# A change to a kernel

A Trainium2 kernel in Tile. Each change is traced through the code before it is run; then its result is given, and at the end why.

## The inputs

From the reference program:

~~~python
D_MODEL = 1024
BATCH = 1
SEQ = 256
DEPTH = 2
GRID_W = 64
CTX_LEN = 256
N_MOD = 9
D_FF = 2816
RMS_EPS = 1e-6
NEG_INF = -1e30
GLA_HEADS = 4
GLA_DK = 128
GLA_DV = 256
GLA_LR = 16
GLA_TAU = 16.0
GLA_CHUNK = 64
NAT_HEADS = 16
NAT_HD = 64
WIN_R = 8
WIN_C = 16
GQA_HEADS = 8
GQA_KV_HEADS = 2
GQA_HD = 128
Q_BLOCK = 128
ROPE_BASE = 10000.0
N_BRANCH = 3
BRANCH_W = GLA_HEADS * GLA_DV
IN_SPLITS = (
    GLA_HEADS * GLA_DK,
    GLA_HEADS * GLA_DK,
    GLA_HEADS * GLA_DV,
    GLA_HEADS * GLA_DV,
    2 * GLA_LR,
    NAT_HEADS * NAT_HD,
    NAT_HEADS * NAT_HD,
    NAT_HEADS * NAT_HD,
    GQA_HEADS * GQA_HD,
    GQA_KV_HEADS * GQA_HD,
    GQA_KV_HEADS * GQA_HD,
    D_MODEL, D_MODEL, D_MODEL,
)
IN_WIDTH = sum(IN_SPLITS)
kernel_name = 'hybrid_gla_natten_gqa_macaron_dit'
_drawn_inputs = setup_inputs
def setup_inputs(seed: int = 0) -> dict:
    key = jax.random.key(seed)
    ks = jax.random.split(key, 20)
    f32 = jnp.float32
    def dense(k, shape, fan_in):
        return jax.random.normal(k, shape, f32) * fan_in ** -0.5
    def gain(k, shape):
        return 1.0 + 0.1 * jax.random.normal(k, shape, f32)
    return {
        'x': jax.random.normal(ks[0], (BATCH, SEQ, D_MODEL), f32),
        'c': jax.random.normal(ks[1], (BATCH, D_MODEL), f32),
        'ctx': jax.random.normal(ks[2], (BATCH, CTX_LEN, D_MODEL), f32),
        'c_ctx': jax.random.normal(ks[3], (D_MODEL,), f32),
        'w_mod': dense(ks[4], (DEPTH, D_MODEL, N_MOD * D_MODEL), D_MODEL),
        'b_mod': 0.01 * jax.random.normal(ks[5], (DEPTH, N_MOD * D_MODEL), f32),
        'norm_g': gain(ks[6], (DEPTH, 3, D_MODEL)),
        'ffn_w_in': dense(ks[7], (DEPTH, 2, D_MODEL, 2 * D_FF), D_MODEL),
        'ffn_w_out': dense(ks[8], (DEPTH, 2, D_FF, D_MODEL), D_FF),
        'w_in': dense(ks[9], (DEPTH, D_MODEL, IN_WIDTH), D_MODEL),
        'gla_fg_w2': dense(ks[10], (DEPTH, 2, GLA_LR, GLA_HEADS * GLA_DK), GLA_LR),
        'gla_fg_b': 0.1 * jax.random.normal(ks[11], (DEPTH, 2, GLA_HEADS * GLA_DK), f32),
        'gla_norm_g': gain(ks[12], (DEPTH, GLA_DV)),
        'nat_q_norm': gain(ks[13], (DEPTH, NAT_HD)),
        'nat_k_norm': gain(ks[14], (DEPTH, NAT_HD)),
        'nat_rpb': 0.2 * jax.random.normal(ks[15], (DEPTH, NAT_HEADS, 2 * WIN_R - 1, 2 * WIN_C - 1), f32),
        'gqa_q_norm': gain(ks[16], (DEPTH, GQA_HD)),
        'gqa_k_norm': gain(ks[17], (DEPTH, GQA_HD)),
        'w_branch': dense(ks[18], (DEPTH, N_BRANCH, BRANCH_W, D_MODEL), BRANCH_W),
        'w_out': dense(ks[19], (DEPTH, D_MODEL, D_MODEL), D_MODEL),
    }
def setup_inputs(seed=0):
    import zlib
    import numpy as np
    out = dict(_drawn_inputs(seed))
    spreads = {}
    factors = {'nat_q_norm': 8.0, 'nat_k_norm': 8.0, 'nat_rpb': 8.0, 'gqa_q_norm': 8.0, 'gqa_k_norm': 8.0}
    for name, (base, spread) in spreads.items():
        noise = np.random.default_rng([zlib.crc32(name.encode()), seed]).standard_normal(out[name].shape)
        drawn = base * np.exp(spread * noise) if base else spread * noise
        out[name] = jnp.asarray(drawn.astype(out[name].dtype))
    for name, factor in factors.items():
        out[name] = (out[name] * factor).astype(out[name].dtype)
    return out
~~~

## The kernel

This version passes the check below. Parts that the changes do not touch are left out, as marked.

~~~python
from contextlib import ExitStack
import numpy as np
import concourse.bacc as bacc
import concourse.bass as bass
import concourse.tile as tile
from concourse import mybir
from concourse._compat import with_exitstack
from concourse.bass_utils import run_bass_kernel_spmd
F32 = mybir.dt.float32
F32R = mybir.dt.float32r
I32 = mybir.dt.int32
AF = mybir.ActivationFunctionType
ALU = mybir.AluOpType
AX = mybir.AxisListType
P = 128
D = 1024
KT = D // P
LAT = 256
CTX = 256
NT = LAT + CTX
TT = NT // P
DEPTH = 2
D_FF = 2816
NH = D_FF // P
GRID_W = 64
WIN_C = 16
EPS = 1e-6
NEG_INF = -1e30
C_GQ, C_GK, C_GV, C_GG, C_FG = 0, 512, 1024, 2048, 3072
# ... lines 30 to 36 stand in the diff
LANES = 2
# ... lines 38 to 44 stand in the diff
    def __init__(self):
        self.t = {"PE": 0.0, "DVE": 0.0, "ACT": 0.0, "POOL": 0.0, "DMA": 0.0}
        self.written = {}
        self.read = {}
# ... lines 49 to 51 left out
        self.last = 0.0
# ... lines 53 to 56 left out
    def extent(ap):
        steps = list(ap.ap)
# ... lines 59 to 68 left out
    def ready(self, ap):
# ... lines 70 to 73 left out
    def need(self, ins, outs):
        return max([self.ready(x) for x in ins] + [self.floor.get(x.name, 0.0) for x in outs] + [0.0])
# ... lines 76 to 92 left out
    def took(self, engine, name, ins, outs):
        n = max([x.free_size() for x in ins + outs] + [1])
        if engine == "PE":
            return 0.11 if name == "transpose" else self.matmul(ins, outs[0])
        if engine == "ACT":
            return 0.18 + n / 1200 + (0.2 if len(outs) > 1 else 0.0)
# ... lines 99 to 105 stand in the diff
        self.t[engine] = end
        self.last = end
        for x in ins:
# ... lines 109 to 116 left out
def operands(name, args, kw):
    aps = [x for x in args if isinstance(x, bass.AP)]
    outs = [kw["out"]] if "out" in kw else [aps.pop(0)]
    if name == "tensor_tensor_reduce":
        outs.append(aps[-1])
    ins = aps + [x for k, x in kw.items() if k not in ("out", "accum_out") and isinstance(x, bass.AP)]
    if kw.get("accum_out") is not None:
        outs.append(kw["accum_out"])
    return ins, outs
class Engine:
    def __init__(self, prog, key, engine):
        self.prog, self.key, self.engine = prog, key, engine
    def __getattr__(self, name):
        real = getattr(self.engine, name)
        def call(*args, **kw):
            if name == "dma_start":
                self.prog.clock.dma(args[0])
            elif any(isinstance(x, bass.AP) for x in args):
                ins, outs = operands(name, args, kw)
                self.prog.clock.emit(self.key, name, ins, outs)
            return real(*args, **kw)
        return call
class Gated(Engine):
    def __getattr__(self, name):
        real = getattr(self.engine, name)
        prog, key = self.prog, self.key
        def call(*args, **kw):
            ins, outs = operands(name, args, kw)
            clock = prog.clock
            while not prog.force:
                need = clock.need(ins, outs)
                if key == "PE":
                    wake = need + PE_MARGIN
                else:
                    wake = need - OTHER_SLACK
                    if not prog.first:
                        wake = max(wake, clock.t[key] - QUEUE)
                if wake <= clock.now:
                    break
                yield wake
            clock.emit(key, name, ins, outs)
            return real(*args, **kw)
        return call
class Program:
    def __init__(self, nc, rpool, wpool):
        self.nc = nc
        self.rpool = rpool
        self.wpool = wpool
        self.clock = Clock()
# ... lines 166 to 177 stand in the diff
        while len(self.free) < n:
            yield None
        self.free.sort()
        self.floors = [self.free.pop(0) for _ in range(n)]
    def release(self, n):
        self.free += [self.clock.last] * n
    def later(self, gen, key=None):
        if key is None:
            self.urgent.append(gen)
            return
        waiting = self.chains.setdefault(key, [])
        waiting.append(gen)
        if len(waiting) == 1:
            self.urgent.append(self._chain(waiting))
    def _chain(self, waiting):
        while waiting:
            yield from waiting[0]
            waiting.pop(0)
    def drain(self, key):
        waiting = self.chains.get(key, [])
        while waiting:
            self.round_or_stall()
    def now(self, gen):
        force, self.force = self.force, True
        try:
            while True:
                next(gen)
# ... lines 205 to 208 left out
    def until(self, there):
        while not there():
            yield None
# ... lines 212 to 222 left out
    def call(self, fn):
        self.items.append(("f", None, fn))
    def start(self, name, make, lanes=1):
        self.sides[name] = {"gens": make(), "live": [], "lanes": lanes}
    def side(self, name, make, lanes=1):
        self.call(lambda: self.start(name, make, lanes))
    def finish(self, name):
        def run():
            self.hurry = name
            while name in self.sides:
                self.round_or_stall()
            self.hurry = None
        self.call(run)
    def _resume(self, g):
        try:
            self.wakes.append(next(g))
        except StopIteration:
            return False
        return True
    def _step(self, name):
        s = self.sides[name]
        while True:
            while len(s["live"]) < s["lanes"]:
                g = next(s["gens"], None)
                if g is None:
                    break
                s["live"].append(g)
            if not s["live"]:
                del self.sides[name]
                return
            live = [g for g in list(s["live"]) if self._resume(g)]
            ended = len(live) < len(s["live"])
            s["live"] = live
            if not ended:
                return
    def round(self):
# ... lines 259 to 275 stand in the diff
        self.clock.t["PE"] = max(self.clock.now + 0.01, min(wakes))
    def tick(self, weight=0.0):
        self.round()
    def run(self):
# ... lines 280 to 282 left out
        def load(n):
            while state["loaded"] < min(len(specs), n):
                j = state["loaded"]
                src, a, b = specs[j][:3]
                raw = self.rpool.tile([P, a, b], F32, name="w_raw", tag="r", padded_shape=[P, 1024 // b, b])
                old = raws.get(j - RAW_BUFS)
                if old is not None:
                    self.clock.floor[raw.name] = self.clock.read.get(old.name, 0.0)
                self.clock.dma(raw)
                self.nc.sync.dma_start(raw, src)
                raws[j] = raw
                state["loaded"] += 1
        def splitter():
            for j, (src, a, b, do, halves) in enumerate(specs):
                while j > state["ci"] + SPLIT_AHEAD or (j >= SPLIT_BUFS and j - SPLIT_BUFS not in ended):
                    yield None
                load(j + 1)
# ... lines 300 to 311 left out
        self.load = load
# ... lines 313 to 325 left out
        self.round = round_with_splits
        for kind, _, fn in self.items:
# ... lines 328 to 346 left out
def tile_backbone(ctx: ExitStack, tc: tile.TileContext, I: dict, out: bass.AP):
# ... lines 348 to 350 left out
    lay = ctx.enter_context(tc.tile_pool(name="lay", bufs=1))
    sml = ctx.enter_context(tc.tile_pool(name="sml", bufs=4))
    slot = ctx.enter_context(tc.tile_pool(name="slot", bufs=SLOTS))
    upool = ctx.enter_context(tc.tile_pool(name="upool", bufs=16))
    rpool = ctx.enter_context(tc.tile_pool(name="rpool", bufs=RAW_BUFS))
# ... lines 356 to 359 left out
    prog = Program(nc, rpool, wpool)
# ... lines 361 to 365 left out
    prog.gact, prog.ggp = gact, ggp
    def S(name):
        return slot.tile([P, 512], F32, name=name, tag="s")
    def SS(name, n):
        if 2 * n <= 512:
            t = S(name)
            return t[:, :n], t[:, n : 2 * n]
        return S(name)[:, :n], S(name)[:, :n]
# ... lines 374 to 390 left out
        yield from gpe.matmul(o, a, b, start=start, stop=stop)
# ... lines 392 to 415 left out
        yield from gdve.tensor_tensor(r32(lo), src, hi, op=ALU.subtract)
    def rsqrt(src, n, scale):
# ... lines 418 to 421 left out
        yield from gdve.tensor_scalar(v, src, scale, EPS, op0=ALU.mult, op1=ALU.add)
        yield from gdve.tensor_scalar(s.bitcast(I32), v.bitcast(I32), 1, None, op0=ALU.logical_shift_right)
        yield from gdve.tensor_scalar(y.bitcast(I32), s.bitcast(I32), -1, 0x5F3759DF, op0=ALU.mult, op1=ALU.add)
        yield from gdve.tensor_scalar(v, v, -0.5, None, op0=ALU.mult)
        for _ in range(3):
            yield from gdve.tensor_tensor(a, y, y, op=ALU.mult)
            yield from gdve.tensor_tensor(a, a, v, op=ALU.mult)
            yield from gdve.scalar_tensor_tensor(y, a, 1.5, y, op0=ALU.add, op1=ALU.mult)
        return y
    ident = cst.tile([P, P], F32, name="ident")
    act.dma_start(ident, I["k_ident"])
    tri = cst.tile([P, 3, P], F32, name="tri")
    gp.dma_start(tri, I["k_tri"])
    colmask = cst.tile([P, GRID_W], F32, name="colmask")
    gp.dma_start(colmask, I["k_colmask"])
    ones = cst.tile([P, P], F32, name="ones")
# ... lines 438 to 444 stand in the diff
        act.dma_start(cs[:KT, :P], I["c"].rearrange("o (k p) -> (o k) p", p=P))
        act.dma_start(cs[KT : 2 * KT, :P], I["c_ctx"].rearrange("(k p) -> k p", p=P))
        st["cs"] = cs
        st["x_in"] = {}
        for g in range(2):
            for t in range(TT):
                src = I["x"][0, t * P : (t + 1) * P, :] if t < 2 else I["ctx"][0, (t - 2) * P : (t - 1) * P, :]
# ... lines 452 to 456 left out
        for j in range(4):
            ws = []
            for kt in range(KT):
                w = S("mod_w")
                src = I["w_mod"][0, kt * P : (kt + 1) * P, : 2 * D].rearrange("p (s n) -> p s n", s=2)
                sync.dma_start(w.rearrange("p (s n) -> p s n", s=2), src[:, :, j * 256 : (j + 1) * 256])
                ws.append(w)
            st["first_w"].append(ws)
            prog.load(2 * (j + 1) if j < 2 else 4)
    def first_mm(j, h):
        if h == 0:
            st["first_ps"] = side_bank("mod")
        for kt in range(4 * h, 4 * h + 4):
            mod_mm(st["first_ps"], kt, st["first_w"][j][kt])
        if h == 1:
            st["first_ev"] = S("mod_ev")
            dve.tensor_copy(st["first_ev"], st["first_ps"])
    def first_u(j):
# ... lines 475 to 478 left out
        dve.tensor_reduce(t, src, axis=AX.X, op=ALU.add)
        tiles = slice(2 * j, 2 * j + 2)
        bias = st["vec", 0][:, :16].rearrange("p (s k) -> p s k", s=2)[:, :, tiles].unsqueeze(3).broadcast_to([P, 2, 2, 2])
        mod = st["mod", 0][:, :16, :].rearrange("p (s k) r -> p s k r", s=2)[:, :, tiles, :]
        dve.tensor_tensor(mod, t.rearrange("p (s k) r -> p s k r", s=2), bias, op=ALU.add)
        A = prog.now(norm_scale(0, 0, 2 * j, 2 * j + 2))
        for k in range(2 * j, 2 * j + 2):
            hi, lo = r32(U("u_hi")), r32(U("u_lo"))
            ts = []
            for r in range(2):
# ... lines 489 to 493 left out
                ts.append(t)
# ... lines 495 to 538 left out
    def lead(k, r):
# ... lines 540 to 543 left out
    def load_vectors(l):
# ... lines 545 to 547 left out
        eng.dma_start(stg[0:72, :P], I["b_mod"][l].rearrange("(r p) -> r p", p=P))
        eng.dma_start(stg[72:96, :P], I["norm_g"][l].rearrange("i (r p) -> (i r) p", p=P))
        eng.dma_start(stg[96:98, :P], I["gla_norm_g"][l].rearrange("(r p) -> r p", p=P))
        for j in range(2):
            eng.dma_start(stg[98:99, j * 64 : (j + 1) * 64], I["nat_q_norm"][l : l + 1, :])
            eng.dma_start(stg[99:100, j * 64 : (j + 1) * 64], I["nat_k_norm"][l : l + 1, :])
    def turn_vectors(l):
# ... lines 555 to 557 left out
        vec = lay.tile([P, 100], F32, name=f"vec{l}")
        dve.tensor_copy(vec, pt[:, :100])
        st["vec", l] = vec
# ... lines 561 to 563 left out
        dve.tensor_scalar(half[:, 0:2], vec[:, 96:98], 0.5, None, op0=ALU.mult)
        dve.tensor_scalar(half[:, 2:3], vec[:, 98:99], 64.0**-0.5, None, op0=ALU.mult)
        st["half", l] = half
    def mod_mm(ps, kt, w):
        q = kt % 4
        mm(ps[32 * q : 32 * q + 32, :], scv[:, kt, :], w, kt < 4, kt >= 4)
# ... lines 570 to 590 stand in the diff
                    if kt == 0:
                        yield from gdve.tensor_scalar(a, ws[kt], c, None, op0=ALU.mult)
                    else:
                        yield from gdve.scalar_tensor_tensor(a, ws[kt], c, a, op0=ALU.mult, op1=ALU.add)
        yield from prog.banks(1)
        ps = side_bank("mod")
        n = 32 * len(acc)
        for q, a in reversed(list(enumerate(acc))):
            yield from gmm(ps[32 * q : 32 * q + 32, :], ones[:, :32], a, True, True)
        ev = S("mod_ev")
        yield from gact.copy(ev[:n, :], ps[:n, :])
        ps = side_bank("mod_t")
        for b in range(4):
            yield from gpe.transpose(ps[:, b * P : b * P + n], ev[:n, b * P : (b + 1) * P], ident[:n, :n])
        src = ps.rearrange("p (b q r i) -> p b q r i", b=4, q=2, r=2)
        for j, (l, g) in enumerate(blocks):
# ... lines 607 to 614 stand in the diff
            st["mod_w", b] = []
            for kt in range(KT):
                w = S("mod_w")
                sync.dma_start(w, I["w_mod"][l, kt * P : (kt + 1) * P, g * 512 : (g + 1) * 512])
                st["mod_w", b].append(w)
                yield from prog.pace(name, 3.0)
        prog.side(name, lambda: (load(b) for b in blocks))
    def norm_square(m, c):
# ... lines 623 to 629 left out
        elif m < 6:
            a = S("sq_sum")
            yield from gdve.tensor_tensor(a[:, c], st["sq"][0][:, c], q[:, c], op=ALU.add)
            st["sq"] = [a]
        elif c.start == 0:
            st["sq"].append(q)
    def norm_chain(l, i, r, n):
        mod = st["mod", l]
        w = slice(r * LAT, (r + 1) * LAT)
        if r == 0:
            st["A"] = prog.now(norm_scale(l, i, 0, KT))
            st["u"] = [(r32(U("u_hi")), r32(U("u_lo"))) for _ in range(KT)]
            st["done"] = [0, 0]
        yield from prog.banks(1)
        ps = side_bank("n_ss")
        qs = st["sq"]
        for t in range(2):
            c = slice((2 * r + t) * P, (2 * r + t + 1) * P)
            for j, q in enumerate(qs):
                yield from gmm(ps[:, 256 + t : 257 + t], q[:, c], ones[:, 0:1], j == 0, j == len(qs) - 1)
        rstd = yield from rsqrt(ps[:, 256:258], 2, 1.0 / D)
        dg = yield from norm_diag(rstd, LAT)
        rb = ps[:, :LAT]
        yield from gmm(rb, ones, dg, True, True)
        B = mod[:, 24 * i : 24 * i + 8, :]
        ts = {}
        for step in range(KT + 2):
            k = step
            if k < KT:
                ts[k] = S("n_t")[:, :LAT]
                yield from gdve.scalar_tensor_tensor(ts[k], x[k][:, w], st["A"][:, k, r : r + 1], rb, op0=ALU.mult, op1=ALU.mult)
            if step == KT - 1:
                prog.release(1)
            k = step - 1
            if 0 <= k < KT:
                hi = st["u"][k][0][:, w]
                yield from gdve.tensor_scalar(hi, ts[k], B[:, k, r : r + 1], None, op0=ALU.add)
            k = step - 2
            if k >= 0:
                hi, lo = (a[:, w] for a in st["u"][k])
                yield from gdve.scalar_tensor_tensor(lo, ts.pop(k), B[:, k, r : r + 1], hi.bitcast(F32), op0=ALU.add, op1=ALU.subtract)
                st["done"][r] = k + 1
# ... lines 672 to 678 stand in the diff
    def norm_fill(l, i, blocks):
        evs = []
        for b in blocks:
            ps = side_bank("mod")
            ws = st.pop(("mod_w", b))
            for h in range(2):
                for kt in range(4 * h, 4 * h + 4):
                    mod_mm(ps, kt, ws[kt])
# ... lines 687 to 689 left out
            evs.append((b, ev))
        def late():
            for b, ev in evs:
# ... lines 693 to 698 left out
                yield from gdve.tensor_reduce(t, src, axis=AX.X, op=ALU.add)
                l, g = b
                bias = st["vec", l][:, 4 * g : 4 * g + 4].unsqueeze(2).broadcast_to([P, 4, 2])
                yield from gdve.tensor_tensor(st["mod", l][:, 4 * g : 4 * g + 4, :], t, bias, op=ALU.add)
                prog.release(1)
        if evs:
            prog.start(("mods", l, i), lambda: iter([late()]))
# ... lines 706 to 711 left out
    def norm_scale(l, i, k0, k1):
        vec, mod = st["vec", l], st["mod", l]
        A = sml.tile([P, KT, 2], F32, name="n_A", tag="n_A")[:, : k1 - k0, :]
        g = vec[:, 72 + 8 * i + k0 : 72 + 8 * i + k1].unsqueeze(2).broadcast_to([P, k1 - k0, 2])
        sc = mod[:, 24 * i + 8 + k0 : 24 * i + 8 + k1, :]
        yield from gdve.scalar_tensor_tensor(A, sc, 1.0, g, op0=ALU.add, op1=ALU.mult)
        return A
    def norm(l, i, n, blocks):
        def run():
            if n == LAT:
                norm_start(l, i, 0, n)
            norm_fill(l, i, blocks)
# ... lines 724 to 730 stand in the diff
            def fn(w):
                if both and part == 0:
                    hold["w"] = w
                    return
                ws = [(0, hold["w"]), (1, w)] if both else [(part, w)]
                for p, _ in ws:
                    if kh == 0:
                        hold[p] = [acc_bank("up") for _ in range(2)]
                parts = [slice(r, r + LAT) for r in range(0, n, LAT)] if both else [slice(0, n)]
                order = [(kk, r) for r in range(len(parts)) for kk in range(4)]
                for kk, r in sorted(order) if lead and both else order:
                    k, c = 4 * kh + kk, parts[r]
                    if lead and both:
                        lead(k, r)
                    elif both:
                        need(r, k)
                    uh, ul = st["u"][k]
                    for p, (wh, wl) in ws:
                        for m in range(2):
                            s = slice(m * P, (m + 1) * P)
                            mm3(hold[p][m][:, c], (wh[:, kk, s], wl[:, kk, s]), (uh[:, c], ul[:, c]), k + r == 0, k == KT - 1 and c is parts[-1])
                        prog.tick(0.25 * (c.stop - c.start) / NT)
                if kh:
                    for p, _ in ws:
                        evac(mp, p)
            return fn
        def evac(mp, part):
# ... lines 758 to 770 left out
        def gates():
# ... lines 772 to 774 left out
        def update(f, c, ps):
            r = c.start // LAT
            dve.scalar_tensor_tensor(x[f][:, c], ps, hold["g"][:, f, r : r + 1], x[f][:, c], op0=ALU.mult, op1=ALU.add)
# ... lines 778 to 788 left out
            def start(w):
                for r in range(2):
                    hold["d", r] = [acc_bank("dn") for _ in range(2)]
                    part(w, *ks[0], r)
# ... lines 793 to 805 left out
        def down(fp, k0, k1, first, last, final):
            def fn(w):
                wh, wl = w
                if first:
                    hold["d"] = [acc_bank("dn") for _ in range(2)]
                for k in range(k0, k1):
                    for m in range(2):
                        s = slice(m * P, (m + 1) * P)
                        mm3(
                            hold["d"][m][:, :n],
                            (wh[:, k - k0, s], wl[:, k - k0, s]),
                            hold["h", k],
                            first and k == k0,
                            last and k == k1 - 1,
                        )
                    prog.tick(0.25 * n / NT)
                if not last:
                    return
                for m in range(2):
                    f = 2 * fp + m
                    for r in range(n // LAT):
                        c = slice(r * LAT, (r + 1) * LAT)
                        update(f, c, hold["d"][m][:, c])
                if final and square:
                    for m in range(2):
                        prog.later(norm_square(2 * fp + m, slice(0, n)), "sq")
# ... lines 832 to 839 stand in the diff
                order = [(0, 0), (1, 0), (0, 1), (1, 1)] if mp == 0 else [(0, 0), (0, 1), (1, 0), (1, 1)]
                for j, (part, kh) in enumerate(order):
                    c0 = part * D_FF + mp * 256
# ... lines 843 to 857 stand in the diff
                    for (k0, k1), (fn, kept) in zip(ks, last_down(ks)):
                        prog.chunk(wsrc(w_dn, k0, k1, fp * 256, fp * 256 + 256), k1 - k0, 256, fn, kept=kept)
                    continue
                for k0 in range(a, b, 4):
                    k1 = min(k0 + 4, b)
                    prog.chunk(
                        wsrc(w_dn, k0, k1, fp * 256, fp * 256 + 256),
                        k1 - k0,
                        256,
                        down(fp, k0, k1, k0 == a, k1 == b, b == NH),
                    )
        if ahead:
            prog.finish(("ahead", l, i))
    def proj_f(l, c0, n, evac, w=None, ksrc="u"):
        w = I["w_in"][l] if w is None else w
        hold = {}
        def use(kh):
            def fn(p):
                wh, wl = p
                if kh == 0:
                    hold["b"] = [acc_bank("pf") for _ in range(2)]
                for kk in range(4):
                    k = 4 * kh + kk
                    uh, ul = st[ksrc][k]
                    for m in range(2):
                        s = slice(m * P, (m + 1) * P)
                        mm3(hold["b"][m][:, :n], (wh[:, kk, s], wl[:, kk, s]), (uh[:, :n], ul[:, :n]), k == 0, k == KT - 1)
# ... lines 885 to 943 left out
    def gla_decay_project(l, nq):
# ... lines 945 to 978 left out
        def fg():
# ... lines 980 to 994 left out
    def gla_project(l, hp, nq, middle=None):
# ... lines 996 to 1011 left out
    def gla_head(l, h, nq):
        ntq = nq // P
        yield from prog.until(lambda: h in st["gk"] and "fg" in st and ("gw2", h // 2) in st)
        fg, q, k = st["fg"], st["gq"].pop(h), st["gk"].pop(h)
        yield from prog.until(lambda: (TT - 1, h // 2) in st["gv"])
        v = [st["gv"][t, h // 2][:, (h % 2) * 256 : (h % 2) * 256 + 256] for t in range(TT)]
        zs, las, es, eis, egs, qe, qe2, kin, kf, kx, kt, att = ([None] * 2 for _ in range(12))
# ... lines 1019 to 1131 left out
        at = S("g_at")[:, :nq]
        yield from gdve.tensor_tensor(at, att[0], att[1], op=ALU.add)
# ... lines 1134 to 1153 left out
        on = {}
# ... lines 1155 to 1205 left out
        for mp in range(4):
# ... lines 1207 to 1219 left out
    def attn_weights(res, heads, tables, need_ctx):
        sc, mx, sm, p = {}, {}, {}, {}
        blocks = {0: 1, 1: 1, 2: 2}
# ... lines 1223 to 1338 left out
        st[kind, key] = (r32(hi), r32(lo))
    def attn_values(po, res, v, need_ctx):
        def product(o, w, x, j, start, stop):
            s = slice(j * 256, j * 256 + 256)
            if isinstance(w, tuple):
                yield from gmm3(o, w, (x[0][:, s], x[1][:, s]), start, stop)
            else:
                yield from gmm(o, w, x[:, s], start, stop)
        heads = range(len(po))
        for kc in range(4):
            for hd in heads:
                yield from product(po[hd][:, :LAT], v(hd, kc), res[hd][kc // 2], kc % 2, kc == 0, kc == 3)
        if need_ctx:
            for j in range(2):
                for hd in heads:
                    yield from product(po[hd][:, LAT:], v(hd, 2 + j), res[hd][2], j, j == 0, j == 1)
    def head_norm(raw, hd, nb):
# ... lines 1356 to 1358 left out
        for t in range(nt):
            sq = S("h_sq")
            yield from gact.activation(sq[:, :w], raw[t][:, :w], AF.Square)
            yield from gdve.tensor_reduce(
                ss[:, t * nb : (t + 1) * nb], sq[:, :w].rearrange("p (b e) -> p b e", e=hd), axis=AX.X, op=ALU.add
            )
        rstd = yield from rsqrt(ss[:, : nt * nb], nt * nb, 1.0 / hd)
        for t in range(nt):
            v = raw[t][:, : nb * hd].rearrange("p (b e) -> p b e", e=hd)
# ... lines 1368 to 1378 stand in the diff
                balanced_copy(o, ps)
                raw.append(o)
                if kind == "v":
                    st["nv", t, g] = o
            proj_t(l, c0 + 512 * g, tiles, ev)
            if kind != "v":
                prog.side(("nat", kind, g), lambda kind=kind, raw=raw: iter([post(kind, raw)]))
    def nat_pair(l, j, need_ctx):
        yield from prog.until(lambda: ("nraw", "q", j // 4) in st and ("nraw", "k", j // 4) in st)
        yield from turn_split("nq", j, st["nraw", "q", j // 4], j % 4, st["half", l][:, 2:3], True)
        yield from turn_split("nk", j, st["nraw", "k", j // 4], j % 4, st["vec", l][:, 99:100], False)
        qT, kT = st.pop(("nq", j)), st.pop(("nk", j))
        res = [{}, {}]
        tables, heads = [], []
        for hh in range(2):
            h = 2 * j + hh
            rel = S("n_rel")
            src = bass.AP(
                tensor=I["nat_rpb"].tensor,
# ... lines 1398 to 1402 left out
            win = bass.AP(tensor=rel.tensor, offset=rel.offset, ap=[list(rel.ap[0]), [31, 6], [1, GRID_W]])
            yield from ggp.tensor_tensor(
                table.rearrange("p (j k) -> p j k", k=GRID_W), win, colmask.unsqueeze(1).broadcast_to([P, 6, GRID_W]), op=ALU.add
# ... lines 1406 to 1436 left out
        for kind, key, scale in (("q", "gqa_q_norm", 128.0**-0.5), ("k", "gqa_k_norm", 1.0)):
# ... lines 1438 to 1453 left out
    def gqa_project(l, nq):
        prog.call(lambda: gqa_tables(l))
        def post(kind, raw, nb, first):
# ... lines 1457 to 1461 left out
            for t in range(nt):
# ... lines 1463 to 1478 left out
                rot.append(o)
            if kind == "q":
                st["qrot", first // 4] = rot
                return
            for b in range(nb):
                yield from turn_split("qk", b, rot, b, None, False)
        for kind, c0, tiles, nb, first in (
            ("k", C_QK, TT, 2, 0),
            ("q", C_QQ, nq // P, 4, 0),
            ("q", C_QQ + 512, nq // P, 4, 4),
        ):
            raw = []
            def ev(t, ps, kind=kind, raw=raw):
                o = S("q_raw")
                balanced_copy(o, ps)
                raw.append(o)
                if kind == "k":
                    hi, lo = SS("q_v", 256)
# ... lines 1497 to 1499 left out
                    prog.later(split())
                    st["qv", t] = (r32(hi), r32(lo))
            proj_t(l, c0, tiles, ev)
            prog.side(
# ... lines 1504 to 1512 stand in the diff
        n = NT if need_ctx else LAT
        yield from prog.banks(1)
        po = side_bank("q_o")
        yield from attn_values([po], res, lambda _, t: tuple(a[:, kv * P : (kv + 1) * P] for a in st["qv", t]), need_ctx)
        hi, lo = SS("y2", n)
        yield from split_to(hi, lo, po[:, :n])
        prog.release(1)
        st["y2"][h] = (r32(hi), r32(lo))
    def split_y1(n):
        st["y1"] = []
        for j in range(KT):
            y = st.pop(("y1", j))
            hi, lo = SS("y1_2", n)
            st["y1"].append((r32(hi), r32(lo)))
            def split(j=j, y=y, hi=hi, lo=lo):
# ... lines 1528 to 1545 stand in the diff
                    z = st["zt"][m]
                    dve.scalar_tensor_tensor(z, t, 1.0, ps, op0=ALU.add, op1=ALU.mult)
                    st["z", f] = z
                else:
                    w = S("m_w")[:, :n]
                    dve.scalar_tensor_tensor(w, t, 1.0, ps, op0=ALU.add, op1=ALU.mult)
                    z = st["z", f]
                    dve.tensor_tensor(z, z, w, op=ALU.add)
                if i == 2:
                    def split():
                        hi, lo = SS("z_2", n)
                        yield from split_to(hi, lo, z)
# ... lines 1558 to 1574 stand in the diff
            g = sml.tile([P, KT, 2], F32, name="mx_g", tag="mx_g")
            dve.tensor_scalar(g, st["mod", l][:, 40:48, :], 0.5, None, op0=ALU.mult)
            hold["g"] = g
        def update(f, c, ps):
            r = c.start // LAT
            dve.scalar_tensor_tensor(x[f][:, c], ps, hold["g"][:, f, r : r + 1], x[f][:, c], op0=ALU.mult, op1=ALU.add)
            prog.drain("sq")
            prog.now(norm_square(f, c))
        def last_fn(kh):
            def fn(w):
# ... lines 1585 to 1587 left out
                for r in range(2):
                    c = slice(r * LAT, (r + 1) * LAT)
                    ps = [acc_bank("pf")[:, :LAT] for _ in range(2)]
                    for k in range(KT):
                        wh, wl = hold[k // 4]
                        zh, zl = st["zs"][k]
                        for m in range(2):
                            s = slice(m * P, (m + 1) * P)
                            mm3(ps[m], (wh[:, k % 4, s], wl[:, k % 4, s]), (zh[:, c], zl[:, c]), k == 0, k == KT - 1)
                        prog.tick(0.125)
                    for m in range(2):
# ... lines 1599 to 1605 stand in the diff
                    prog.chunk(wsrc(I["w_out"][l], 4 * kh, 4 * kh + 4, 768, 1024), 4, 256, last_fn(kh), kept=kh == 0)
                break
            def ev(m, ps, mp=mp):
                f = 2 * mp + m
                if f < 6 or n == LAT:
                    for r in range(n // LAT):
                        c = slice(r * LAT, (r + 1) * LAT)
                        dve.scalar_tensor_tensor(
                            x[f][:, c], ps[:, c], hold["g"][:, f, r : r + 1], x[f][:, c], op0=ALU.mult, op1=ALU.add
                        )
                prog.later(norm_square(f, slice(0, n)), "sq")
            proj_f(l, 256 * mp, n, ev, w=I["w_out"][l], ksrc="zs")
    def mixer(l, ahead):
        need_ctx = l < DEPTH - 1
        nq = NT if need_ctx else LAT
# ... lines 1621 to 1629 stand in the diff
        gla_decay_project(l, nq)
# ... lines 1631 to 1659 stand in the diff
    def store(fp):
        yield from prog.banks(1)
        ps = side_bank("o_t")
# ... lines 1663 to 1670 left out
        sync.dma_start(
            out[0, :, fp * 256 : (fp + 1) * 256].rearrange("(t p) c -> p t c", p=P),
            o.rearrange("p (t c) -> p t c", t=2),
# ... lines 1674 to 1701 stand in the diff
    same = (i[:, None] // 64) == (i[None, :] // 64)
    upper = same & (i[:, None] <= i[None, :])
    tri = np.stack([upper, same & (i[:, None] >= i[None, :]), upper | ~same], axis=1)
    col = (GRID_W - 1) - i % GRID_W
    start = np.clip(col - WIN_C // 2, 0, GRID_W - WIN_C)
    key = np.arange(GRID_W)
    inside = (key[None, :] >= start[:, None]) & (key[None, :] < start[:, None] + WIN_C)
# ... lines 1709 to 1722 left out
def kernel(**inputs):
    arrays = {k: np.asarray(v) for k, v in inputs.items()}
    arrays.update(shape_constants())
    nc = bacc.Bacc("TRN2", target_bir_lowering=False, num_devices=1)
    aps = {
        k: nc.dram_tensor(k, v.shape, mybir.dt.from_np(v.dtype), kind="ExternalInput").ap() for k, v in arrays.items()
# ... lines 1729 to 1734 left out
~~~

## The check

Each version is built for the chip and then run in the instruction-level simulator with its race detector on. The run must end, and the outputs must be finite and agree with the reference within bounds. A version can fail by a data race, a semaphore race, a deadlock, NaN or inf, wrong values, a read of memory that it has not written, or a refusal by the build. The simulator fills memory that was never written with NaN and refuses most reads of bytes that still belong to an earlier tile. Tile gives a tile its slot at its first write; tiles of one tag take their slots in the order in which the code first writes them, while other ready work may be reordered; a deadlock over slots is found when the kernel is built.

## Change 1, to the kernel above

~~~diff
--- before.py
+++ after.py
@@ -30,7 +30,7 @@
 C_NQ, C_NK, C_NV = 3104, 4128, 5152
 C_QQ, C_QK = 6176, 7200
 C_GATE = 7712
-RAW_BUFS = 4
+RAW_BUFS = 3
 SPLIT_BUFS = 3
 SPLIT_AHEAD = 2
 SLOTS = 54
@@ -38,7 +38,7 @@
 PE_MARGIN = 0.5
 OTHER_SLACK = 0.1
 QUEUE = 1.0
-MOD_SPAN = 270.0
+MOD_PACE = 42.0
 def r32(ap):
     return ap.bitcast(F32R)
 class Clock:
@@ -99,7 +99,7 @@
         if engine == "POOL":
             return 0.1 + n * 0.00235
         both = sum(not x.space == bass.MemoryType.PSUM and x.free_size() > 64 for x in ins) > 1
-        return 0.1 + n / 960 * (1.5 if both else 1.1)
+        return 0.15 + n / 960 * (1.8 if both else 1.15)
     def emit(self, engine, name, ins, outs):
         start = max(self.t[engine], self.need(ins, outs))
         end = start + self.took(engine, name, ins, outs)
@@ -166,12 +166,14 @@
         self.items = []
         self.sides = {}
         self.urgent = []
+        self.norms = []
         self.free = [0.0] * 4
         self.force = False
         self.first = False
         self.hurry = None
         self.wakes = []
         self.paced = {}
+        self.paused = set()
         self.kept = set()
         self.chains = {}
     def banks(self, n):
@@ -259,17 +261,18 @@
         self.wakes = []
         n = self.clock.count
         self.first = True
-        for g in list(self.urgent):
-            if not self._resume(g):
-                self.urgent.remove(g)
+        for waiting in (self.norms, self.urgent):
+            for g in list(waiting):
+                if not self._resume(g):
+                    waiting.remove(g)
         self.first = False
-        for name in list(self.sides):
+        for name in sorted(self.sides, key=lambda name: name == "mods"):
             if name in self.sides:
                 self._step(name)
         return self.clock.count > n
     def round_or_stall(self):
-        sides, urgent = len(self.sides), len(self.urgent)
-        if self.round() or len(self.sides) < sides or len(self.urgent) < urgent:
+        waiting = len(self.sides) + len(self.urgent) + len(self.norms)
+        if self.round() or len(self.sides) + len(self.urgent) + len(self.norms) < waiting:
             return
         wakes = [w for w in self.wakes if w is not None]
         assert wakes, "the sides wait for each other"
@@ -438,7 +441,7 @@
     dve.memset(ones, 1.0)
     x = [cst.tile([P, NT], F32, name=f"x{k}") for k in range(KT)]
     scv = cst.tile([P, KT, 32], F32, name="scv")
-    st = {}
+    st = {"gated": set(), "th": {}}
     def first_load():
         act.preload_act_table_set("silu_and_others")
         cs = S("cs")
@@ -570,21 +573,21 @@
     def mod_sum(ps, ev):
         for b in range(4):
             pe.transpose(ps[:, b * P : (b + 1) * P], ev[:, b * P : (b + 1) * P], ident)
-    def mod_load(l, g):
-        ws = []
-        for kt in range(KT):
-            w = S("mod_w")
-            sync.dma_start(w, I["w_mod"][l, kt * P : (kt + 1) * P, g * 512 : (g + 1) * 512])
-            ws.append(w)
-        return ws
     def mod_gen(blocks, key, us):
         acc = []
+        yield from prog.until(lambda: key not in prog.paused or prog.hurry == key)
         for l, g in blocks:
             yield from prog.pace(key, 0.0)
-            ws = mod_load(l, g)
+            yield from prog.until(lambda: ("vec", l) in st)
+            ws = []
             acc += [S("mod_acc") for _ in range(2)]
             for kt in range(KT):
                 yield from prog.pace(key, us / KT)
+                while len(ws) < min(KT, kt + 3):
+                    k = len(ws)
+                    w = S("mod_w")
+                    sync.dma_start(w, I["w_mod"][l, k * P : (k + 1) * P, g * 512 : (g + 1) * 512])
+                    ws.append(w)
                 for r in range(2):
                     c = scv[:, kt, r : r + 1]
                     a = acc[r - 2]
@@ -607,8 +610,19 @@
             bias = st["vec", l][:, 4 * g : 4 * g + 4].unsqueeze(2).broadcast_to([P, 4, 2])
             yield from gdve.tensor_tensor(st["mod", l][:, 4 * g : 4 * g + 4, :], src[:, :, j, :, 0], bias, op=ALU.add)
         prog.release(1)
-    def mod_side(name, blocks, us):
-        prog.side(name, lambda: (mod_gen(blocks[i : i + 2], name, us) for i in range(0, len(blocks), 2)))
+        st["mod_done"].update(blocks)
+    def mod_side(blocks):
+        st["mod_done"] = set()
+        prog.start(
+            "mods", lambda: (mod_gen(blocks[i : i + 2], "mods", MOD_PACE) for i in range(0, len(blocks), 2))
+        )
+    def mod_need(l, k0, k1):
+        def run():
+            prog.hurry = "mods"
+            while any((l, g) in st["mod_blocks"] and (l, g) not in st["mod_done"] for g in range(k0 // 4, k1 // 4)):
+                prog.round_or_stall()
+            prog.hurry = None
+        prog.call(run)
     def mod_prefetch(name, blocks):
         def load(b):
             l, g = b
@@ -672,7 +686,7 @@
             while r == 0 and n > LAT and k == 3 and st["done"][1] < 4:
                 yield None
     def norm_start(l, i, r, n):
-        prog.later(norm_chain(l, i, r, n))
+        prog.norms.append(norm_chain(l, i, r, n))
     def need(r, k):
         while st["done"][r] <= k:
             prog.round_or_stall()
@@ -724,7 +738,7 @@
         prog.call(run)
     def wsrc(w, k0, k1, c0, c1):
         return w[k0 * P : k1 * P, c0:c1].rearrange("(k p) n -> p k n", p=P)
-    def ffn(l, i, which, n, square, extra=(), ahead=(), lead=None):
+    def ffn(l, i, which, n, square, ahead=(), lead=None):
         w_up, w_dn = I["ffn_w_in"][l, which], I["ffn_w_out"][l, which]
         hold = {}
         def up(mp, part, kh, both=False):
@@ -832,8 +846,6 @@
                 if final and not square:
                     prog.later(store(fp))
             return fn
-        if extra and not lead:
-            mod_side(("ffn", l, i), extra, MOD_SPAN / len(extra))
         for a, b in ((0, 12), (12, NH)):
             for mp in range(a // 2, b // 2):
                 both = mp == 0
@@ -843,15 +855,16 @@
                     prog.chunk(wsrc(w_up, 4 * kh, 4 * kh + 4, c0, c0 + 256), 4, 256, up(mp, part, kh, both), halves=lead and both, kept=both and part == 0)
                 if both and lead:
                     prog.call(lambda: load_vectors(1))
-                    mod_side(("ffn", l, i), extra, MOD_SPAN / len(extra))
+                    prog.call(lambda: mod_side(st["mod_blocks"]))
             if a == 0:
+                mod_need(l, 24 * i + 16, 24 * i + 24)
                 prog.call(gates)
                 if late_vectors:
                     prog.call(late_vectors.pop())
             for fp in range(4):
                 if a and fp == 0:
-                    if extra:
-                        prog.finish(("ffn", l, i))
+                    if square:
+                        mod_need(square[0], 24 * square[1], 24 * square[1] + 16)
                     mod_prefetch(("ahead", l, i), ahead)
                 if a and fp == 3 and square:
                     ks = [(a, a + 2), (a + 2, a + 6), (a + 6, b)]
@@ -1368,11 +1381,13 @@
             yield from gdve.tensor_tensor(
                 v, v, rstd[:, t * nb : (t + 1) * nb].unsqueeze(2).broadcast_to([P, nb, hd]), op=ALU.mult
             )
-    def nat_project(l, g, nq):
+    def nat_project(l, g, nq, kinds="qkv"):
         def post(kind, raw):
             yield from head_norm(raw, 64, 8)
             st["nraw", kind, g] = raw
         for kind, c0, tiles in (("q", C_NQ, nq // P), ("k", C_NK, TT), ("v", C_NV, TT)):
+            if kind not in kinds:
+                continue
             raw = []
             def ev(t, ps, kind=kind, raw=raw):
                 o = S("n_raw")
@@ -1504,9 +1519,11 @@
                 ("gqa", kind, first),
                 lambda kind=kind, raw=raw, nb=nb, first=first: iter([post(kind, raw, nb, first)]),
             )
-    def gqa_head(h, need_ctx):
+    def gqa_head(h, need_ctx, there=None):
         kv = h // 4
         res = [{}]
+        if there:
+            yield from prog.until(there)
         yield from prog.until(lambda: ("qrot", h // 4) in st and ("qk", kv) in st)
         yield from turn_split("qq", h, st["qrot", h // 4], h % 4, None, False)
         yield from attn_weights(res, [(st.pop(("qq", h)), st["qk", kv])], None, need_ctx)
@@ -1528,18 +1545,19 @@
                 yield from gact.copy(r32(hi), y)
                 yield from (ggp if j % 2 else gdve).tensor_tensor(r32(lo), y, hi, op=ALU.subtract)
             prog.now(split())
-    def branch(l, i, n, ready=None, middle=None):
-        th = {}
-        def gate(mp):
+    def branch(l, i, n, ready=None, middle=None, gates=None):
+        def gate(mp, i=i):
             def ev(m, ps):
-                t = S("m_t")[:, :n]
+                if m == 0:
+                    st["tht"] = SS("m_t", n)
+                t = st["tht"][m]
                 act.activation(t, ps, AF.Tanh, scale=0.5)
-                th[2 * mp + m] = t
+                st["th"][i, 2 * mp + m] = t
             proj_f(l, C_GATE + D * i + 256 * mp, n, ev)
         def product(mp):
             def ev(m, ps):
                 f = 2 * mp + m
-                t = th.pop(f)
+                t = st["th"].pop((i, f))
                 if i == 0:
                     if m == 0:
                         st["zt"] = SS("z", n)
@@ -1558,17 +1576,20 @@
                         st["zs"][f] = (r32(hi), r32(lo))
                     prog.later(split())
             proj_f(l, 256 * mp, n, ev, w=I["w_branch"][l, i], ksrc=f"y{i}")
-        gate(0)
-        gate(1)
+        done = st["gated"]
+        for b in gates or (i,):
+            for mp in range(4 if gates else 2):
+                if (l, b, mp) not in done:
+                    gate(mp, b)
+                    done.add((l, b, mp))
         if ready:
             ready()
-        product(0)
-        product(1)
-        if middle:
-            middle()
-        for mp in (2, 3):
-            gate(mp)
+        for mp in range(4):
+            if (l, i, mp) not in done:
+                gate(mp)
             product(mp)
+            if mp == 1 and middle:
+                middle()
     def merge_out(l, n):
         hold = {}
         def gates():
@@ -1599,7 +1620,9 @@
                         update(6 + m, c, ps[m])
                     norm_start(l, 2, r, n)
             return fn
+        mod_need(l, 40, 48)
         prog.call(gates)
+        mod_need(l, 48, 64)
         for mp in range(4):
             if mp == 3 and n > LAT:
                 for kh in range(2):
@@ -1621,9 +1644,9 @@
         n = nq
         def reset():
             st["y2"] = [None] * KT
-            st["zs"] = {}
+            st["zs"], st["th"] = {}, {}
             st["gq"], st["gk"], st["gv"] = {}, {}, {}
-            for key in [k for k in st if k == "fg" or k[0] in ("gw2", "nraw", "nv", "qrot", "qk", "qv")]:
+            for key in [k for k in st if k in ("fg", "y1") or k[0] in ("gw2", "nraw", "nv", "qrot", "qk", "qv")]:
                 del st[key]
             act.preload_act_table_set("natural_log_exp_and_others")
         prog.call(reset)
@@ -1631,29 +1654,33 @@
         prog.side("gla", lambda: (gla_head(l, h, nq) for h in range(4)), lanes=2)
         gla_project(l, 1, nq)
         nat_project(l, 0, nq)
+        nat_project(l, 1, nq, "q")
         prog.finish("gla")
-        prog.finish(("nat", "q", 0))
-        prog.finish(("nat", "k", 0))
-        prog.side("nat", lambda: (nat_pair(l, j, need_ctx) for j in range(8)), lanes=LANES)
-        nat_project(l, 1, nq)
+        prog.call(lambda: prog.paused.add("mods"))
+        heads = [lambda j=j: nat_pair(l, j, need_ctx) for j in range(8)]
+        heads += [lambda h=h: gqa_head(h, need_ctx, (lambda: "y1" in st) if need_ctx else None) for h in range(8)]
+        prog.side("heads", lambda: (make() for make in heads), lanes=LANES)
+        nat_project(l, 1, nq, "kv")
+        def wait(there):
+            def run():
+                while not there():
+                    prog.round_or_stall()
+            prog.call(run)
         def ready1():
-            prog.finish("nat")
+            wait(lambda: all(("y1", j) in st for j in range(8)))
             prog.call(lambda: split_y1(n))
-            for kind, first in (("k", 0), ("q", 0), ("q", 4)):
-                prog.finish(("gqa", kind, first))
-            prog.side("gqa", lambda: (gqa_head(h, need_ctx) for h in range(8)), lanes=LANES)
         if need_ctx:
             gla_gate(l, nq)
             branch(l, 0, n)
             gqa_project(l, nq)
-            branch(l, 1, n, ready=ready1)
         else:
             gqa_project(l, nq)
             gla_gate(l, nq)
-            branch(l, 0, n, middle=ready1)
-            branch(l, 1, n)
+            branch(l, 0, n)
+        branch(l, 1, n, ready=ready1, gates=None if need_ctx else (1, 2))
         def ready2():
-            prog.finish("gqa")
+            prog.finish("heads")
+            prog.call(lambda: prog.paused.discard("mods"))
         branch(l, 2, n, ready=ready2, middle=lambda: mod_prefetch(("ahead", l), ahead))
         merge_out(l, n)
         prog.finish(("ahead", l))
@@ -1674,28 +1701,22 @@
         )
     prog.call(first_load)
     prog.call(first_tokens)
-    blocks = iter([(l, g) for l in range(DEPTH) for g in range(18)])
-    def take(n):
-        return [next(blocks) for _ in range(n)]
-    take(4)
+    fill = {(0, 1): [(0, 16)], (0, 2): [(0, 17)], (1, 0): [(1, 4)], (1, 1): [(1, 15)], (1, 2): [(1, 16), (1, 17)]}
+    filled = [b for bs in fill.values() for b in bs]
+    st["mod_blocks"] = [(l, g) for l in range(DEPTH) for g in range(18) if (l, g) not in filled][4:]
     late_vectors = [lambda: turn_vectors(1)]
     for l in range(DEPTH):
         last = l == DEPTH - 1
         n = LAT if last else NT
-        extra = take((12, 10)[l])
-        ahead = take(1)
-        ffn(l, 0, 0, NT, (l, 1), extra, ahead, None if l else lead)
-        norm(l, 1, NT, ahead)
-        ahead = take(2 if last else 1)
-        mixer(l, ahead)
-        norm(l, 2, n, ahead)
+        ffn(l, 0, 0, NT, (l, 1), fill[l, 1], None if l else lead)
+        norm(l, 1, NT, fill[l, 1])
+        mixer(l, fill[l, 2])
+        norm(l, 2, n, fill[l, 2])
         if last:
             ffn(l, 2, 1, n, None)
         else:
-            extra = take(4)
-            ahead = take(1)
-            ffn(l, 2, 1, n, (l + 1, 0), extra, ahead)
-            norm(l + 1, 0, n, ahead)
+            ffn(l, 2, 1, n, (l + 1, 0), fill[l + 1, 0])
+            norm(l + 1, 0, n, fill[l + 1, 0])
     prog.run()
 def shape_constants():
     i = np.arange(P)
~~~

### Trace

1. Hunks in order.
- `RAW_BUFS` 4 to 3: `rpool` tag "r" slots.
- `MOD_SPAN` becomes `MOD_PACE`; the DVE cost in `took` changes. Both touch only the emission clock.
- `norms`, `paused` added; `round` resumes `norms` before `urgent` and steps "mods" last.
- `st` gains "gated", "th".
- `mod_gen` loads `mod_w` (tag "s") three ahead and runs as one side "mods"; `mod_need` added.
- `norm_start` appends to `norms`.
- `ffn` loses `extra`; `mod_need` before `gates` and before the last down pass.
- `nat_project(kinds)`, `gqa_head(there)`.
- `branch`: `m_t` from `SS`, gates may be hoisted.
- `merge_out`: two `mod_need`.
- `reset` deletes "y1".
- `mixer`: one side "heads", "mods" paused during it.
- Main loop: `fill` and `mod_blocks`.

2. `RAW_BUFS`. `first_load` calls `prog.load(2)`, `load(4)`, `load(4)`, `load(4)`, so four raw tiles meet three slots. Raw 3 is issued on the sync queue at j=1, before the `mod_w` loads of j=2,3, and needs raw 0 released. Does the split of raw 0 depend on anything behind raw 3? It reads raw 0 only, and split buffers 0 to 2 are free. The splitter emits in the first round, presumably, which would fall inside `first_tokens` or the first chunk. If its engine queue held `first_u(2)` work before the split, a cycle would form; the split engines (lines 300 to 311) and the lead order (495 to 543) are left out. Tile also schedules ready work out of program order, so no cycle follows from the printed lines.

3. Block count. 36 blocks, 6 in `filled`, leaves 30; `[4:]` drops (0,0) to (0,3), leaving 26 = 13 pairs. List: (0,4)…(0,15), (1,0)…(1,3), (1,5)…(1,14). `acc` has 4 entries per pair, n=128, matching `q=2, r=2`. No pair crosses layers.

4. Readers of `mod`, column 4g to 4g+3 per block.
- Layer 0: gates 16:24 (blocks 4,5) needed at a==0; norm 1 24:40 (6–9) via `square`; merge 40:48 (10,11); 48:64 (12–15); ffn 2 gates 64:72 are (0,16), (0,17), filled in `norm(0,1)` and `norm(0,2)`.
- Layer 1: 0:16 via `square=(1,0)`; 16:24 is (1,4), filled in `norm(1,0)`, plus (1,5) by `mod_need(1,16,24)`; 24:40 and 40:48 covered; `mod_need(1,48,64)` waits for 12–14, and (1,15) was filled in `norm(1,1)`, long before; (1,16), (1,17) filled in `norm(1,2)`.
- Filled blocks are written by `late()` in side ("mods",l,i). The tightest case is `gates` after six `mp` of up chunks, the same distance as in the earlier assignment, where (0,16), (0,17) also came through `ahead`. `late()` has all those ticks to emit.
- `st["mod", 1]` must exist at (1,0); it is reached only after `until(("vec", l) in st)`, and `turn_vectors(1)` runs at a==0 of the first ffn. Its creation line is in 561 to 563, left out.
- `mod_done` is set in `mod_side`, called after mp 0, before the first `mod_need` runs.

5. Pause. Can `mod_need` spin on a paused side? The `until` passes when `hurry == "mods"`, and `ready2` discards the pause before `merge_out`. A pair already started continues through the pause, holding four `mod_acc` and some `mod_w` slots. `finish("heads")` sets `hurry="heads"`; a paused generator yields None, but heads give wakes. Closed.

6. Streaming loads. kt=0 loads 0,1,2; kt=3 loads up to 5; kt=5 reaches 7; kt=7 loads nothing. `ws[kt]` always exists. Each `w` is DMA written before its DVE read, ordered by Tile. Peak live `mod_w` drops from 8 to about 3.

7. `reset` and "y1". The key test `k in ("fg","y1")` for tuples is false, and `k[0]` for strings "gated", "th" is one letter. Layer 0 `reset`: is "y1" present earlier? Only `split_y1` sets it. In layer 1 it is deleted, and `there` is None anyway. `branch(l,1)` products read `st["y1"]` after `ready1` queues `split_y1`.

8. Heads, layer 0. Lanes=2 take nat pairs 0–7 first. Pairs 0–3 wait on ("nraw","q",0), ("nraw","k",0) by their own `until`, which replaces the removed `finish` calls. They start during `nat_project(l,1,"kv")`, after `st["nv",t,0]` exists. Pairs 4–7 need ("nraw","k",1); the v chunks for g=1 come right after k. Could pair 4 reach its values before ("nv",t,1) exists? Three of pairs 0–3 must finish first, and the old order had the same projection with three groups; now only two groups precede. With PE-gated pairs each lasting many ticks, these pairs outlast k and v of about eight chunks; the lookup itself is in 1406 to 1436, left out.
GQA heads enter lanes when pairs end, yield None on "y1". Does the last nat pair still get a lane? When pair 6 ends, head 0 takes one lane, pair 7 keeps the other and finishes, so `wait` ends. ("y1",j) is popped only in `split_y1`, which runs forced by `prog.now`, with no side interleaving.

9. Heads, layer 1. `gqa_project` precedes, and heads wait on "qrot" and "qk". `st["qv",t]` is assigned in the k evacuation, its split is in `urgent`, resumed each round long before attention values. "qrot" from layer 0 is deleted in `reset`. GQA heads may run before `split_y1`; they write `y2[h]` only. `split_y1` takes no bank in the printed lines.

10. `branch`. `prog.chunk` queues at trace time, so `done` is trace-time state. Layer 0, i=0: gates 0,1 marked; mp=2,3 gated then multiplied. `st["th"]` keys (i,f) are written before the product chunk pops them. Layer 1, i=1 with gates (1,2): eight gate groups, 16 `th`, n=256 so one slot each pair: 8 slots. i=2: mp 0,1 already done, none repeated; all popped once. `st["tht"]` made at m=0 is used at m=1 of the same group. For n=512 `SS` gives two slots as before; both written by ACT in order.

11. Slots, 54 of tag "s". Layer 1 peak during hoisted gates: `th` 8, `z` 4, nraw q1 (2), k1 (4), nv (8), qrot 4, qk up to 4, qv 4, y1 up to 4–8, y2, two lanes of temporaries. That reaches roughly 45 to 55; lane temporaries are in omitted lines, so no exact total forms. Layer 0 holds q1 raw (4 slots) during GLA with mods running. The pause and the `SS` packing can each cut the layer 1 peak. A slot deadlock at build is possible, not shown.

12. Banks. `late`, `mod_gen`, norm chains each take one of four via `banks` and release. `norms` priority changes only emission order. `round_or_stall` counts all three lists. All PSUM ordering stays with Tile.

13. Weighing. No read precedes its writer in emission order on the printed lines, and no operand changes engine or memory. The ranked possibilities are a slot deadlock from hoisted gates and merged heads (step 11), then raw 3 against three slots (step 2), then a missing "nv" key. The riskiest new access is `norm_scale(1,2)` reading columns 56:64, closed by `mod_need(l, 48, 64)` and the fill of (1,15) in `norm(1,1)`. The forecast is a pass, with D as the likely failure otherwise.

Verdict before the run: it passes the check (chance of passing: 62 in 100).

### Result

The version deadlocked.

~~~text
DeadlockException: Deadlock detected!
Tile w_raw_167 (needed by I-168, InstDMACopy from kernel.py::295) is waiting for a slot of tag 'r' of pool 'rpool' (bufs=3); all of that tag's slots are held by w_raw_145, w_raw_147, w_raw_165.
If the tiles on a line above must be live at the same time, raise bufs= for their tag or give some of them another tag.
  line 1752, in kernel: with tile.TileContext(nc) as tc:
~~~

## Trying a fix

The DMA of `w_raw_167` (I-168) waits for a tag 'r' slot, and `w_raw_145`, `w_raw_147` and `w_raw_165` hold all three. The names count up by two per load: 145 and 147 are raws 0 and 1 from j=0, eight `mod_w` loads of j=1 follow, then raws 2 and 3 are 165 and 167. `first_load` thus asks for four raws before the splits that release raw 0. `RAW_BUFS` 4 to 3 set this off, because `prog.load(2 * (j + 1) if j < 2 else 4)` kept the old count. Step 2 described the overfill but dismissed it. The cycle likely closes through first-layer work ahead of the splits, which needs the later `mod_w` loads queued behind raw 3. A repair can cap this early prefetch at the pool size; restoring four buffers would undo the change. No other printed load has a fixed four.

~~~diff
--- before.py
+++ after.py
@@ -466,5 +466,5 @@
                 ws.append(w)
             st["first_w"].append(ws)
-            prog.load(2 * (j + 1) if j < 2 else 4)
+            prog.load(min(2 * (j + 1), RAW_BUFS))
     def first_mm(j, h):
         if h == 0:
~~~

The early prefetch now loads raws 0, 1 and 2 into three slots, so the `mod_w` loads of j=2 and j=3 no longer stand behind a blocked DMA. Raw 3 follows later through `load(j + 1)` in `splitter` at the latest. The risks left are a load ahead in the omitted lines that also assumes four, and a shortage among the 54 slots of tag "s" where hoisted gates and merged heads meet. A pass is more likely than not. Chance of passing: 80 in 100.

The patched version passed the check.

The run confirms that capping the preload removes the deadlock; it was not run on a chip. It does not show what kept raw 0 from release, where the try guessed at left-out lines. The patch cures the fault and gives up the early load of raw 3. "restoring four buffers would undo the change" is too strong: `RAW_BUFS = 4`, another place to mend, would take back one line of it.

## Why change 1 failed

A tile's first write needs a free slot, so a preload traced ahead of its readers may count more tiles of one tag than that tag's `bufs` only where the release of the earlier tiles depends on nothing that stands behind the waiting write. Before the change the pool gave every preloaded tile a slot of its own, and none of those first writes had to wait for a release. With the cap the preload counts are 2, 3, 3, 3, and raw 3 is left to a later load, in the splitter at the latest, whose `load(j + 1)` asks for it only at j = 3.

On a chip. The build stops while the instructions are being ordered, so no program exists and nothing reaches a chip.

The trace in hindsight. Step 2 counted correctly that "four raw tiles meet three slots", then dismissed it: "Tile also schedules ready work out of program order, so no cycle follows from the printed lines." It assumed that reordering would release raw 0 in time. Neither that nor the timing of "The splitter emits in the first round" was checked, and the step itself noted that the split lines were left out, so it should have stayed open.

The printed code showed the mismatch: the literal 4 equalled the old `RAW_BUFS`, and `raws.get(j - RAW_BUFS)`, which serves only the emission clock, takes raw 3 to follow raw 0 into its slot.

Step 13 ranked this second, behind a deadlock over tag "s" (step 11). The patched version keeps `SLOTS = 54`, the hoisted gates and the merged heads, and shows neither that deadlock nor the missing "nv" key of step 8. The block counts of steps 3 and 4 hold on recount.

To carry over. When a change lowers a pool's `bufs` constant, look for literals that equal the old value and count the tiles of that tag written before the first reader is traced. Treat a count above the new `bufs` as the leading risk unless printed lines show that the release needs nothing behind the waiting write.
